# One encoder step with differential and latent attention and gated feed-forward

A Trainium2 kernel in Tile, and a series of changes to it. Each change is traced through the code, then its result is given.

The kernel runs one encoder layer over 64 sample, 16 meta and 512 prompt tokens, with float32 operands split into high and low float32r parts so that three matmuls stand for one product. The gate and up projections and all but the last block of the down projection use the seven-product scheme in `winograd`: ScalarE and VectorE split the weights, GpSimdE and VectorE form weight sums, TensorE accumulates into PSUM banks, and `take` copies or adds the banks into SBUF. In the last up call and in every down call that goes through `winograd`, `CHAIN` gives the order 1, 5, 6, 2, 7, 3, 4 and lets products with the same letter accumulate in one bank. Weight tiles, sums, operands and results sit in slots of the pools `fr`, `fw`, `fb`, `bc`, `yp` and `yy`, and a tile takes its slot at its first write. Tracked reads and writes of tiles order the engines, and a tile laid on the bytes of a closed pool waits for the last reader of what lay there.

## The inputs

The reference program's inputs, by name, type and shape:

~~~text
x_prompt: float32 [1, 512, 2048]
x_sample: float32 [1, 64, 2048]
cache_diff_k: float32 [1, 1, 128, 8, 2, 64]
cache_diff_v: float32 [1, 1, 128, 8, 128]
cache_mla_ckv: float32 [1, 1, 128, 256]
cache_mla_krope: float32 [1, 1, 128, 64]
meta_tokens: float32 [16, 2048]
rel_bias: float32 [32, 8]
norm_attn_g: float32 [1, 2048]
w_in: float32 [1, 2048, 3904]
diff_lambda: float32 [1, 4, 64]
diff_subln_g: float32 [1, 128]
mla_q_norm_g: float32 [1, 512]
mla_w_uq: float32 [1, 512, 1536]
mla_kv_norm_g: float32 [1, 256]
mla_w_ukv: float32 [1, 256, 2048]
w_out: float32 [1, 2048, 2048]
norm_ffn_g: float32 [1, 2048]
ffn_w_gate: float32 [1, 2048, 5632]
ffn_w_up: float32 [1, 2048, 5632]
ffn_w_down: float32 [1, 5632, 2048]
final_norm_g: float32 [2048]
~~~

## The kernel

This version passes the check below. Parts that the changes do not touch are left out, as marked.

~~~python
import math
from contextlib import ExitStack
import numpy as np
import concourse.bass as bass
import concourse.tile as tile
from concourse import mybir
from concourse._compat import with_exitstack
F32 = mybir.dt.float32
F32R = mybir.dt.float32r
AF = mybir.ActivationFunctionType
ALU = mybir.AluOpType
AX = mybir.AxisListType
PSUM = bass.MemoryType.PSUM
DRAM = bass.MemoryType.DRAM
P = 128
D = 2048
KC = D // P
SEQ, NM, NS, PAST = 512, 16, 64, 128
OWN = NS + NM
T = OWN + SEQ
TH = T // 2
TP = T + PAST
TQ = NS + SEQ
QH = TQ // 2
KEPT = ((0, NS, 0), (OWN, SEQ, NS))
TPH = TP // 2
H = 8
DH = 64
QL, KVL = 512, 256
FF = 5632
FC = FF // P
EPS = 1e-6
LAM_INIT = 0.8 - 0.6 * math.exp(-0.3 * 0)
MLA_SCALE = (128 + 64) ** -0.5
BIG = 2.0**100
NREL = 656
OFF_K, OFF_V, OFF_CQ, OFF_CKV, OFF_KR = 1024, 2048, 3072, 3584, 3840
WR_BUFS, WH_BUFS, Z_BUFS, OT_BUFS = 2, 2, 3, 4
class Streams:
    def __init__(self):
        self.now = 0.0
        self.live = []
        self.slots = {}
    def bank(self, name, bufs):
        self.slots[name] = [0.0] * bufs
    def take(self, name):
        free = self.slots[name]
        while not free or free[0] > self.now:
            yield max(free[0] - self.now, 0.01) if free else 0.1
        free.pop(0)
    def give(self, name, delay):
        self.slots[name].append(self.now + delay)
        self.slots[name].sort()
    def spawn(self, rank, gen, after=()):
        e = dict(rank=rank, gen=gen, ready=self.now, after=list(after), done=False)
        self.live.append(e)
        return e
# ... lines 58 to 76 left out
    def __init__(self, tc, streams):
        self.tc, self.streams, self.pe = tc, streams, tc.nc.tensor
    def matmul(self, out, lhsT, rhs, start, stop):
        n = int(np.prod(rhs.shape[1:]))
        self.streams.now += max(n, 256) * (0.00042 if rhs.dtype == F32R else 0.00168)
        self.tc.keep_in_program_order(self.pe.matmul(out, lhsT, rhs, start=start, stop=stop))
    def transpose(self, out, in_, identity):
        self.streams.now += 0.11
        self.tc.keep_in_program_order(self.pe.transpose(out, in_, identity))
# ... lines 86 to 93 left out
):
    nc = tc.nc
    V, S, G = nc.vector, nc.scalar, nc.gpsimd
    st = Streams()
    PE = OrderedTensorEngine(tc, st)
    cp = ctx.enter_context(tc.tile_pool(name="cp", bufs=1, reuse_waits="tile"))
    dp = ctx.enter_context(tc.tile_pool(name="dp", bufs=1, space=DRAM))
    wp_cm = tc.tile_pool(name="wp", bufs=2, side="right", reuse_waits="tile")
    wp = wp_cm.__enter__()
    S.preload_act_table_set("natural_log_exp_and_others")
    def load(dst, src):
        nc.sync.dma_start(dst, src)
    def store(dst, src):
        nc.sync.dma_start(dst, src)
    def const(name, shape, src):
        t = cp.tile(shape, F32, name=name)
        load(t, src)
        return t
    ident = const("ident", [P, P], c_ident)
    def f32(ap):
        return ap.bitcast(F32)
    def sub_lo(lo, src, hi):
        V.tensor_tensor(lo, src, f32(hi), op=ALU.subtract)
    def split(hi, lo, src):
        S.activation(hi, src, AF.Copy)
        sub_lo(lo, src, hi)
    def split_scaled(hi, lo, src, g):
        S.activation(hi, src, AF.Copy, scale=g)
        V.scalar_tensor_tensor(lo, src, g, f32(hi), op0=ALU.mult, op1=ALU.subtract)
    def rsqrt(r, v):
        S.activation(r, v, AF.Ln)
        S.activation(r, r, AF.Exp, scale=-0.5)
        V.tensor_tensor(v, v, r, op=ALU.mult)
        V.scalar_tensor_tensor(v, v, -0.5, r, op0=ALU.mult, op1=ALU.mult)
        V.scalar_tensor_tensor(r, v, 1.5, r, op0=ALU.add, op1=ALU.mult)
    def weights(src, kcs, cols, dup=False, pool=None):
        pool = pool or wp
        wr = pool.tile([P, kcs, cols], F32, name="wr", tag="wr", bufs=WR_BUFS)
# ... lines 132 to 137 left out
        wh = pool.tile([P, kcs, cols], F32R, name="wh", tag="wh", bufs=WH_BUFS)
        wl = pool.tile([P, kcs, cols], F32R, name="wl", tag="wl", bufs=WH_BUFS)
        split(wh, wl, wr)
        return wh, wl
    def mm3(outs, wh, wl, xh, xl, start, stop):
        n = len(outs)
        for p, (w, x) in enumerate(((wh, xh), (wh, xl), (wl, xh))):
            for i in range(n):
                PE.matmul(outs[i], w, x[i], start=start and p == 0, stop=stop and p == 2)
    def halves(ap):
        n = ap.shape[1] // 2
        return [ap[:, 0:n], ap[:, n:2 * n]]
    def half_rows(wsrc, hf, dup=False):
        return weights(wsrc[hf * 8 * P:(hf + 1) * 8 * P, :].rearrange("(k p) c -> p k c", p=P), 8, P, dup)
    def project(ps, wsrc, xs, dup=False, ready=None):
        for hf in range(2):
            wh, wl = ready[hf] if ready else half_rows(wsrc, hf, dup)
            for k in range(8):
                kc = hf * 8 + k
                mm3([ps[:, 0, 0:TH], ps[:, 1, 0:TH]], wh[:, k, :], wl[:, k, :],
                    halves(xs[kc][0]), halves(xs[kc][1]), kc == 0, kc == KC - 1)
                yield 0
    def meta_values(vm, src):
        S.activation(vm[64:80], src, AF.Copy)
        V.tensor_tensor(vm[32:48], src, f32(vm[64:80]), op=ALU.subtract)
        S.activation(vm[0:NM], f32(vm[64:80]), AF.Copy)
    def stack_own(v, src):
        S.activation(v[0:NS], src, AF.Copy)
        V.tensor_tensor(v[NS:P], src, f32(v[0:NS]), op=ALU.subtract)
    def probabilities_times_values(pt_b, p5, pm, vm, vkeys, vown, vpast, pool, tbank, pso, pace, done, bufs, transposed):
        def evac(name, src, rows, cols):
            hi = pool.tile([P, cols], F32R, name=name + "h", tag="pkh", bufs=bufs)
            lo = pool.tile([P, cols], F32R, name=name + "l", tag="pkl", bufs=bufs)
            split(hi[0:rows], lo[0:rows], src[0:rows, 0:cols])
            return hi, lo
        def times_values(n, p, c0):
            (vh, vl), (ph, pl) = vkeys[n], p
            for m, (a, b) in enumerate(((vh, ph), (vh, pl), (vl, ph))):
                PE.matmul(po[:, c0:512], a, b, start=False, stop=(n == 3 and m == 2))
        yield from st.take("po")
        po = pso.tile([P, 512], F32, name="po", tag="po")
# ... lines 179 to 216 left out
        p5h = pool.tile([P, 2, NS], F32R, name="p5h")
        p5l = pool.tile([P, 2, NS], F32R, name="p5l")
# ... lines 219 to 227 left out
        po5 = pso.tile([P, 512], F32, name="po", tag="po")
# ... lines 229 to 234 left out
    def ev(ps, n=TH):
        return ps[:, :, 0:n]
    def hv(t, n=T):
        return t[:, 0:n].rearrange("p (a b) -> p a b", a=2)
    xspill = dp.tile([KC, P, TQ], F32, name="xspill")
    x1spill = dp.tile([KC, P, TQ], F32, name="x1spill")
    x2spill = dp.tile([KC, P, TQ], F32, name="x2spill")
    opspill = dp.tile([FC // 2, P, 8, 2, QH], F32, name="opspill")
    mspill = dp.tile([KC, P, TQ], F32, name="mspill")
    trow = dp.tile([H, NREL], F32, name="trow")
    tsk = dp.tile([H, P, NREL], F32, name="tsk")
    def skewed(h, first, rows, cols):
        return bass.AP(tsk.tensor, tsk.offset + h * P * NREL + first, [[NREL - 1, rows], [1, cols]])
    with ExitStack() as ph:
        xp_cm = tc.tile_pool(name="xp", bufs=1, side="right", reuse_waits="tile")
        xp = xp_cm.__enter__()
        az = ph.enter_context(tc.tile_pool(name="az", bufs=1, reuse_waits="tile"))
        pj = ph.enter_context(tc.tile_pool(name="pj", bufs=2, space=PSUM, reuse_waits="tile"))
        pss = ExitStack()
        wide = pss.enter_context(tc.tile_pool(name="pss", bufs=2, space=PSUM, reuse_waits="tile"))
        second = {}
        def pjt():
            return pj.tile([P, 2, 512], F32, name="ps", tag="ps")
        def sbig(name="sp"):
            return wide.tile([P, 2, 512], F32, name=name, tag="sp")
        def sbank(name="sp"):
            return second["bank"].tile([P, 512], F32, name=name, tag="sp")
        def tbank(name="tp"):
            return pst.tile([P, 512], F32, name=name, tag="tp")
        def ztile(name="z"):
            return az.tile([P, T], F32, name=name, tag="z", bufs=Z_BUFS)
        xh = [xp.tile([P, T], F32R, name=f"xh{k}") for k in range(KC)]
        xl = [xp.tile([P, T], F32R, name=f"xl{k}") for k in range(KC)]
        xs1 = list(zip(xh, xl))
        rb = az.tile([P, T], F32, name="rb", tag="rb")
        lamv = az.tile([P, 2], F32, name="lamv")
        ones_r = cp.tile([P, P], F32R, name="ones")
# ... lines 272 to 275 left out
        with tc.tile_pool(name="xn", bufs=1, reuse_waits="tile") as xn:
            first_gain = xn.tile([KC, P], F32, name="first_gain")
            S.dma_start(first_gain, g_attn.rearrange("(c p) -> c p", p=P))
            ssp = az.tile([P, 6, 4], F32, name="ssp")
            V.memset(ssp, 1.0)
            junk = xn.tile([P, 512], F32, name="junk")
            xt_in = {}
            def load_x(cg):
                cs = slice(cg * 512, (cg + 1) * 512)
                for j in (0, 1, 2, 3, 5):
                    o, n = tok[j]
                    t = xn.tile([P, 1 + (j == 3), 512], F32, name="xn", tag=f"xn{j}", bufs=3)
# ... lines 288 to 315 left out
            def load_both(c, start):
                raw[c] = wp.tile([P, 8, P], F32, name="wr", tag="wr", bufs=WR_BUFS)
                for i, o in enumerate((0, OFF_K)):
                    start(raw[c][:, 4 * i:4 * i + 4],
                          w_in[c * 4 * P:(c + 1) * 4 * P, o:o + P].rearrange("(k p) c -> p k c", p=P))
            def split_both(c):
                wh = wp.tile([P, 8, P], F32R, name="wh", tag="wh", bufs=WH_BUFS)
                wl = wp.tile([P, 8, P], F32R, name="wl", tag="wl", bufs=WH_BUFS)
                split(wh, wl, raw[c])
                both[c] = wh, wl
# ... lines 326 to 344 left out
            lamt = xn.tile([P, 4, DH], F32, name="lamt")
# ... lines 346 to 349 left out
            gA = cp.tile([P, KC], F32, name="gA")
# ... lines 351 to 358 left out
            ss = az.tile([P, 6], F32, name="ss")
            rc = az.tile([P, 6], F32, name="rc")
# ... lines 361 to 363 left out
            lprod = xn.tile([P, 2, DH], F32, name="lprod")
            lsum = xn.tile([P, 2], F32, name="lsum")
# ... lines 366 to 373 left out
        pst = ph.enter_context(tc.tile_pool(name="pst", bufs=1, space=PSUM, reuse_waits="tile"))
        pso = ph.enter_context(tc.tile_pool(name="pso", bufs=1, space=PSUM, reuse_waits="tile"))
        psv = pss.enter_context(tc.tile_pool(name="psv", bufs=1, space=PSUM, reuse_waits="tile"))
        zl = ph.enter_context(tc.tile_pool(name="zl", bufs=1, reuse_waits="tile"))
        zx = ph.enter_context(tc.tile_pool(name="zx", bufs=1, reuse_waits="tile"))
        ap_cm = tc.tile_pool(name="ap", bufs=1, reuse_waits="tile")
        ap = ap_cm.__enter__()
        qs = [[[ap.tile([P, T], F32R, name=f"q{i}{c}{s}") for s in "hl"] for c in range(2)] for i in range(2)]
        pt_b = [ap.tile([P, NM + P * (b + 1)], F32, name=f"p{b}") for b in range(4)]
        pmt = ap.tile([80, 512], F32R, name="pm")
        vmt = [ap.tile([80, P], F32R, name=f"vm{i}") for i in range(2)]
        for t in [pmt] + vmt:
            G.memset(f32(t), 0.0)
        p5 = ap.tile([P, 2 * P], F32, name="p5")
        G.memset(p5, 0.0)
        def natural(src32, dst_p, dst_s, keep):
# ... lines 390 to 393 left out
            na = ap.tile([P, 4, P], F32, name="na", tag="na")
# ... lines 395 to 401 left out
            nb = ap.tile([OWN, P], F32, name="nb", tag="nb")
# ... lines 403 to 407 left out
        def keys(h, z, kk):
            c = slice(h * P, (h + 1) * P)
            ck = ap.tile([P, P], F32, name="ck", tag="ck", bufs=2)
# ... lines 411 to 420 left out
        def stack_keys(kk, cols, src):
            for c in range(2):
                S.activation(kk[c][half[c], cols], src[half[c]], AF.Copy)
                V.tensor_tensor(kk[c][half[1 - c], cols], src[half[c]], f32(kk[c][half[c], cols]), op=ALU.subtract)
        def twin_queries(q, z):
            for c in range(2):
                qh, ql = q[c]
                S.activation(qh[half[c]], z[half[c]], AF.Copy)
                V.tensor_tensor(ql[half[c]], z[half[c]], f32(qh[half[c]]), op=ALU.subtract)
                S.activation(qh[half[1 - c]], z[half[c]], AF.Copy)
                V.tensor_tensor(ql[half[1 - c]], z[half[c]], f32(qh[half[c]]), op=ALU.subtract)
        def values(h, z, vh, vl):
            c = slice(h * P, (h + 1) * P)
            cv = ap.tile([P, P], F32, name="cv", tag="ck", bufs=2)
# ... lines 435 to 437 left out
            def keep(na, nb):
                split(vh[:, 1:5, :], vl[:, 1:5, :], na)
                stack_own(vh[:, 0, :], nb[0:NS])
                meta_values(vmt[h % 2], nb[NS:OWN])
# ... lines 442 to 444 left out
        gT = cp.tile([P, rows], F32, name="gT")
        gF, gE, gq, gkv, g08 = (gT[:, a:b] for a, b in ((0, 16), (16, 32), (32, 36), (36, 38), (38, 39)))
        def skew(h):
            G.dma_start(tsk[h], trow[h:h + 1, :].to_broadcast([P, NREL]))
        def diff_attend(h, kk, vh, vl):
            if h + 2 < H:
                skew(h + 2)
            bias = ap.tile([P, 528], F32, name="bias")
            load(bias, skewed(h, 127, P, 528))
            G.memset(bias[0:64, 464:528], -BIG)
            bias5 = ap.tile([NS, P + NS], F32, name="bias5")
            load(bias5, skewed(h, 399, NS, P + NS))
            yield 3.0
            for b in range(5):
                ls = ap.tile([P, 2], F32, name="ls", tag="ls", bufs=4)
# ... lines 460 to 463 left out
                for c in range(2):
                    nm = ap.tile([P, 2], F32, name="nm", tag="nm", bufs=4)
                    e = ap.tile([P, 528], F32, name="e", tag="e", bufs=3)
# ... lines 467 to 492 left out
            o32 = zx.tile([P, TQ], F32, name="o32", tag="o32")
# ... lines 494 to 498 left out
            sq = ap.tile([P, TQ], F32, name="sq")
            r = ap.tile([P, TQ], F32, name="r")
            S.activation(sq, o32, AF.Square)
            sqh = ap.tile([P, TQ], F32R, name="sqh", tag="pkh", bufs=2)
            sql = ap.tile([P, TQ], F32R, name="sql", tag="pkl", bufs=2)
# ... lines 504 to 524 left out
        qsum = zx.tile([P, T], F32, name="qsum", tag="qsum")
        keyed, turned, projected = (dict(done=False) for _ in range(3))
        def projections():
            def taken():
                yield from st.take("ps")
                return pjt()
            def queries(h, ps):
                z = ztile()
                V.scalar_tensor_tensor(hv(z), ev(ps), DH ** -0.5, hv(rb), op0=ALU.mult, op1=ALU.mult)
                st.give("ps", 2.0)
                twin_queries(qs[h % 2], z)
            def new_keys(h, ps):
                z = ztile()
                V.tensor_tensor(hv(z), ev(ps), hv(rb), op=ALU.mult)
                st.give("ps", 2.0)
                kk[h % 2] = [ap.tile([P, TP], F32R, name=f"kk{c}", bufs=2) for c in range(2)]
                stack_keys(kk[h % 2], slice(PAST, TP), z)
                nat[2 * h] = st.spawn(0, keys(h, z, kk[h % 2]))
            def bias_table():
                oh = [zl.tile([32, NREL // 2], F32, name=f"oh{i}", tag=f"zl{i}") for i in range(2)]
                trs = [zl.tile([H, NREL // 2], F32, name=f"trs{i}", tag=f"zl{2 + i}") for i in range(2)]
                rbt = zl.tile([32, H], F32, name="rbt", tag="zl4")
                gains = zl.tile([P, P], F32, name="gains", tag="zl5")
# ... lines 548 to 559 left out
                banks = [tbank("ptr"), pso.tile([P, 512], F32, name="ptr", tag="po")]
# ... lines 561 to 573 left out
            def first_rows():
# ... lines 575 to 577 left out
                banks = [tbank("prb"), pso.tile([P, 512], F32, name="prb", tag="po")]
# ... lines 579 to 593 left out
            for h in range(H):
# ... lines 595 to 605 left out
                else:
                    ps = psv.tile([P, 2, 512], F32, name="ps")
# ... lines 608 to 616 left out
                else:
                    pss.close()
                    second["bank"] = pss.enter_context(tc.tile_pool(name="psb", bufs=2, space=PSUM, reuse_waits="tile"))
                vh = ap.tile([P, 6, P], F32R, name="vh", bufs=2)
                vl = ap.tile([P, 6, P], F32R, name="vl", bufs=2)
# ... lines 622 to 625 left out
            for i in (4, 5, 6, 0, 1, 2, 3):
# ... lines 627 to 635 left out
                zs[i] = (zx if i == 6 else zl).tile([P, T], F32, name=f"zl{i}", tag=f"zl{i}")
# ... lines 637 to 663 left out
        def second_part():
            yield [keyed]
            ap_cm.__exit__(None, None, None)
            mx = second["mx"] = ph.enter_context(tc.tile_pool(name="mx", bufs=1, reuse_waits="tile"))
            for name, shape, src in (("rot", [P, P], c_rot), ("cos", [P, T], c_cos), ("sin", [P, T], c_sin)):
                second[name] = mx.tile(shape, F32, name=name)
                G.dma_start(second[name], src)
            cn = mx.tile([P, 2, P], F32, name="cn")
            load(cn, cache_ckv.rearrange("p (a c) -> p a c", a=2))
            rn = mx.tile([P, 2, 64], F32, name="rn")
            for i in range(2):
                load(rn[:, i, :], cache_kr)
            second["rk"] = [mx.tile([P, TP], F32R, name=f"rk{s}") for s in "hl"]
            second["c"] = [mx.tile([P, 2, TP], F32R, name=f"c{s}") for s in "hl"]
            second["kr"] = mx.tile([P, T], F32, name="kr")
            mo = ph.enter_context(tc.tile_pool(name="mo", bufs=1, reuse_waits="tile"))
            mixh.extend(mo.tile([P, TQ], F32R, name=f"mxh{h}") for h in range(H))
            mixl.extend(mo.tile([P, TQ], F32R, name=f"mxl{h}") for h in range(H))
# ... lines 682 to 691 left out
            aq.append(ph.enter_context(tc.tile_pool(name="aq", bufs=1, side="right", reuse_waits="tile")))
# ... lines 693 to 696 left out
            shared["pm"] = aq[0].tile([80, 512], F32R, name="pm")
            shared["vm"] = aq[0].tile([80, 2 * P], F32R, name="vm")
            shared["p5"] = [aq[0].tile([P, 2 * P], F32, name=f"p5{i}") for i in range(2)]
# ... lines 700 to 702 left out
        def mix_operand(h, src):
            S.activation(mixh[h], src, AF.Copy)
            V.tensor_tensor(mixl[h], src, f32(mixh[h]), op=ALU.subtract)
        def rope(dst, z):
            t = ztile("t")
            for i in range(2):
                c = slice(i * TH, (i + 1) * TH)
                yield from st.take("sp")
                pr = sbank("pr")
                PE.matmul(pr[:, 0:TH], second["rot"], z[:, c], start=True, stop=True)
                V.tensor_tensor(t[:, c], pr[:, 0:TH], second["sin"][:, c], op=ALU.mult)
                st.give("sp", 2.2)
            G.tensor_tensor(dst, z, second["cos"], op=ALU.mult)
            V.tensor_tensor(dst, dst, t, op=ALU.add)
        def latents(cn, rn):
# ... lines 718 to 734 left out
            for j in range(5):
# ... lines 736 to 741 left out
                nn = mx.tile([P, 320], F32, name="nn", bufs=2)
# ... lines 743 to 755 left out
        def query_latents():
            cqh = [aq[0].tile([P, T], F32R, name=f"cqh{i}") for i in range(4)]
            cql = [aq[0].tile([P, T], F32R, name=f"cql{i}") for i in range(4)]
# ... lines 759 to 763 left out
            second["rsq"] = rsq = az.tile([P, T], F32, name="rsq", tag="rb")
# ... lines 765 to 775 left out
        def mix_out():
            for i in range(KC):
# ... lines 778 to 785 left out
                x = zx.tile([P, T], F32, name="xo", tag="zl6" if i % 2 else "qsum")[:, 0:TQ]
# ... lines 787 to 815 left out
        def feed():
            if not small:
                return
            src, shape = small.pop(0)
            wr = second["mx"].tile(shape, F32, name="mr", tag="mr", bufs=2)
            for k in range(shape[1]):
                load(wr[:, k], src[:, k])
            wh = second["mx"].tile(shape, F32R, name="mh", tag="mh", bufs=2)
            wl = second["mx"].tile(shape, F32R, name="ml", tag="ml", bufs=2)
            split(wh, wl, wr)
            ready.append((wh, wl))
        def rotary_queries(j):
# ... lines 828 to 835 left out
            for i in range(2):
                if j % 2:
                    rq.append(aq[0].tile([P, T], F32R, name=f"rq{i}"))
                else:
                    rq.append(zl.tile([P, T], F32R, name=f"rq{i}", tag=f"zl{4 + i}"))
# ... lines 841 to 844 left out
        def pair_values(j):
            wh, wl = ready.pop(0)
            ch, cl = second["c"]
            vh = aq[0].tile([P, 6, 2 * P], F32R, name="vh")
            vl = aq[0].tile([P, 6, 2 * P], F32R, name="vl")
# ... lines 850 to 864 left out
        def queries_keys(h):
            z = yield from q_project(*ready.pop(0), "zn")
            feed()
            qnh = zl.tile([P, T], F32R, name="qnh", tag=f"zl{h % 2}")
            qnl = zl.tile([P, T], F32R, name="qnl", tag=f"zl{2 + h % 2}")
# ... lines 870 to 881 left out
            kmh = aq[0].tile([P, TP], F32R, name="kmh", bufs=2)
            kml = aq[0].tile([P, TP], F32R, name="kml", bufs=2)
# ... lines 884 to 887 left out
        def latent_attend(h, qn, km):
            i = h % 2
            pb = [aq[0].tile([P, NM + P * (b + 1)], F32, name=f"p{b}", bufs=2) for b in range(4)]
            p5 = shared["p5"][i]
            yield 2.0
            for b in range(5):
# ... lines 894 to 898 left out
                nm = aq[0].tile([P, 2], F32, name="nm", tag="nm", bufs=4)
                ls = aq[0].tile([P, 2], F32, name="ls", tag="ls", bufs=4)
                e = aq[0].tile([P, 528], F32, name="e", tag="e", bufs=2)
# ... lines 902 to 913 left out
                for m, (l, r) in enumerate(cuts):
                    S.activation(e[0:n, l:r], sps[m][0:n, 0:r - l], AF.Exp, bias=nm[0:n, 0:1], scale=1.0,
                                 accum_out=ls[0:n, m:m + 1])
                    st.give("sp", 2.4 + 0.002 * (r - l))
                if len(cuts) > 1:
                    V.tensor_tensor(ls[0:n, 0:1], ls[0:n, 0:1], ls[0:n, 1:2], op=ALU.add)
                ls = ls[:, 0:1]
# ... lines 921 to 930 left out
            o32 = zx.tile([P, TQ], F32, name="o32", tag="o32")
# ... lines 932 to 936 left out
        att2 = [None] * H
        scored2 = [dict(done=False) for _ in range(H)]
        valued = [dict(done=False) for _ in range(H // 2)]
        rotary = [None] * (H // 2)
        def heads():
# ... lines 942 to 959 left out
    PE = nc.tensor
    wp_cm.__exit__(None, None, None)
    def pool(name, side="left"):
        cm = tc.tile_pool(name=name, bufs=1, side=side, reuse_waits="tile")
        return cm.__enter__(), lambda: cm.__exit__(None, None, None)
    bc, close_bc = pool("bc", "right")
    rw, close_rw = pool("rw", "right")
    rb2 = rw.tile([P, TQ], F32, name="rb2")
    sq2 = rw.tile([P, TQ], F32, name="sq2")
    operands = {}
    ORDER = (1, 2, 4, 5, 6, 3, 7)
    CHAIN = ((1, "a"), (5, "b"), (6, "a"), (2, "c"), (7, "a"), (3, "b"), (4, "a"))
    WIDE = ((1, "a"), (2, "c"), (4, "d"), (5, "b"), (6, "a"), (3, "b"), (7, "a"))
    def operand(m, p, src):
        hl = bc.tile([P, 2, QH], F32R, name=f"b{p}_{m}")
        hi, lo = hl[:, 0], hl[:, 1]
        S.activation(hi, src, AF.Copy)
        V.tensor_tensor(lo, src, f32(hi), op=ALU.subtract)
        operands[m, p] = (hi, lo)
    def quarters(b1, b2):
        return b1[:, 0:QH], b1[:, QH:TQ], b2[:, 0:QH], b2[:, QH:TQ]
    def token_operands(pool, m, b1, b2):
        b11, b12, b21, b22 = quarters(b1, b2)
        def sum_tile():
            return pool.tile([P, QH], F32, name="bs", tag="bs", bufs=2)
# ... lines 985 to 988 left out
        t = sum_tile()
        G.tensor_tensor(t, b12, b11, op=ALU.subtract)
        operand(m, 5, t)
        yield
        G.tensor_tensor(t, b22, t, op=ALU.subtract)
        operand(m, 6, t)
        yield
        G.tensor_tensor(t, b21, t, op=ALU.subtract)
        operand(m, 4, t)
        yield
        operand(m, 3, b22)
        yield
        t = sum_tile()
        G.tensor_tensor(t, b22, b12, op=ALU.subtract)
        operand(m, 7, t)
        yield
    def load_raw(pool, src, r0, nk, c0, bufs, tag="raw", start=load):
        r = pool.tile([P, nk, 256], F32, name="raw", tag=tag, bufs=bufs)
        start(r, src[r0:r0 + nk * P, c0:c0 + 256].rearrange("(k p) c -> p k c", p=P))
        return r
    pm = ctx.enter_context(tc.tile_pool(name="pm", bufs=8, space=PSUM, reuse_waits="tile"))
    def pmt():
        return pm.tile([P, 512], F32, name="m", tag="m")
    def winograd(wpool, spool, raws, slots, take, banks=None, engine=V, step=lambda: None, stag=("ws", 3),
                 chain=()):
        first, last = not banks, take is not None
        banks = {} if banks is None else banks
        def split_weights(n, srcs):
            wh = wpool.tile([P, n, P], F32R, name="wh", tag="wh", bufs=2)
            wl = wpool.tile([P, n, P], F32R, name="wl", tag="wl", bufs=2)
            k = 0
            for s in srcs:
                split(wh[:, k:k + s.shape[1], :], wl[:, k:k + s.shape[1], :], s)
                k += s.shape[1]
            return wh, wl
        def subtotal(n, engine, op, xs, ys):
            w = spool.tile([P, n, P], F32, name="ws", tag=stag[0], bufs=stag[1])
            k = 0
            for i in range(max(len(xs), len(ys))):
                m = min(x[i].shape[1] for x in (xs, ys) if len(x) > i)
                pick = lambda z: z[i] if len(z) > i and z[i].shape[1] == m else z[0][:, k:k + m, :]
                engine.tensor_tensor(w[:, k:k + m, :], pick(xs), pick(ys), op=op)
                k += m
            return w
        vs = [r.rearrange("p (m t) (f c) -> p t f m c", t=2, f=2) for r in raws]
        n = sum(v.shape[3] for v in vs)
        a11, a12, a21, a22 = ([v[:, t, f] for v in vs] for f in range(2) for t in range(2))
        sums = {}
        def lhs(p):
            if p in (1, 2, 4):
                return split_weights(n, {1: a11, 2: a12, 4: a22}[p])
            if p == 5:
                s = sums[1] = subtotal(n, G, ALU.add, a21, a22)
            elif p == 6:
                s = sums[2] = subtotal(n, engine, ALU.subtract, [sums[1]], a11)
            elif p == 3:
                s = subtotal(n, V, ALU.subtract, a12, [sums[2]])
            else:
                s = subtotal(n, G, ALU.subtract, a11, a21)
            return split_weights(n, [s])
        shared = {}
        for p, name in chain or [(p, p) for p in ORDER]:
            new = name not in shared
            if first:
                shared[name] = banks[p] = shared[name] if not new else pmt()[:, 0:QH]
            wh, wl = lhs(p)
            for k in range(n):
                hi, lo = operands[slots[k], p]
                for x in (hi, lo):
                    PE.matmul(banks[p], wh[:, k, :], x, start=first and new and k == 0 and x is hi, stop=False,
                              skip_group_check=not new)
            for k in range(n):
                hi, lo = operands[slots[k], p]
                PE.matmul(banks[p], wl[:, k, :], hi, start=False, stop=last and k == n - 1,
                          skip_group_check=not new)
            if last:
                take(p, banks)
            step()
    ma, close_ma = pool("ma", "right")
    mx, close_mx = pool("mx")
    mixh, mixl = [], []
    for h in range(H):
        m = ma.tile([P, TQ], F32, name="x", tag="x", bufs=3)
        load(m, mspill[8 + h])
        mixh.append(mx.tile([P, TQ], F32R, name=f"mh{h}"))
        mixl.append(mx.tile([P, TQ], F32R, name=f"ml{h}"))
        split(mixh[h], mixl[h], m)
    ws = {}
    def fetch(n):
        if n < 2 * KC:
            i, r0 = n // 2, 1024 + n % 2 * 512
            ws[n] = weights(w_out[r0:r0 + 512, i * P:(i + 1) * P].rearrange("(k p) c -> p k c", p=P), 4, P, pool=ma)
    for n in range(2):
        fetch(n)
    for i in range(KC):
        x = ma.tile([P, TQ], F32, name="x", tag="x", bufs=3)
        load(x, x1spill[i])
        ps = [pmt()[:, 0:QH] for _ in range(2)]
        for hf in range(2):
            wh, wl = ws.pop(2 * i + hf)
            for k in range(4):
                mm3(ps, wh[:, k, :], wl[:, k, :],
                    halves(mixh[4 * hf + k]), halves(mixl[4 * hf + k]), hf + k == 0, hf + k == 4)
            fetch(2 * i + hf + 2)
        for xi, pi in zip(halves(x), ps):
            V.tensor_tensor(xi, xi, pi, op=ALU.add)
        xg = ma.tile([P, TQ], F32, name="xg", tag="xg", bufs=2)
# ... lines 1096 to 1098 left out
        else:
            G.tensor_tensor(rb2, x, x, op=ALU.mult)
            G.tensor_tensor(sq2, sq2, rb2, op=ALU.add)
        store(x2spill[i], x)
        if i % 2:
            for _ in token_operands(ma, i // 2, xe, xg):
                pass
        xe = xg
        if i == 2:
            raw0 = load_raw(rw, w_gate, 0, 8, 0, 1)
    close_mx()
    fr, close_fr = pool("fr")
    fw, close_fw = pool("fw")
    banks0 = {}
    winograd(fw, ma, [raw0], range(4), None, banks0, stag=("wr", WR_BUFS))
    close_ma()
    fb, close_fb = pool("fb", "right")
    def squad(dtype=F32):
        return fr.tile([P, 4, QH], dtype, name="s", tag="s", bufs=1)
    def combined(c11, c12, c21, c22, chain):
        s4 = None if chain else squad()
        s = {}
        copied = {1: c11, 5: c22, 6: c12, 4: c21}
        added = {2: (c11,), 7: (c22,) if chain is CHAIN else (c22, c21), 3: (c12,)}
        def take_sums(p, banks):
            if p in copied:
                S.activation(copied[p], banks[p], AF.Copy)
            else:
                for c in added[p]:
                    V.tensor_tensor(c, c, banks[p], op=ALU.add)
        if chain:
            return take_sums
        def take(p, banks):
            if p == 1:
                s[1] = s4[:, 0]
                S.activation(s[1], banks[1], AF.Copy)
            elif p == 6:
                s[2] = s4[:, 1]
                V.tensor_tensor(s[2], s[1], banks[6], op=ALU.add)
                V.tensor_tensor(c12, s[2], banks[5], op=ALU.add)
            elif p == 3:
                V.tensor_tensor(c12, c12, banks[3], op=ALU.add)
            elif p == 7:
                V.tensor_tensor(s[2], s[2], banks[7], op=ALU.add)
                V.tensor_tensor(c22, s[2], banks[5], op=ALU.add)
                V.tensor_tensor(c21, s[2], banks[4], op=ALU.add)
            elif p == 2:
                V.tensor_tensor(c11, s[1], banks[2], op=ALU.add)
        return take
    def builder(m0, count, plain, by_product=False):
        places = {1: 0, 2: 1, 4: 2, 5: 3} if plain else {1: 0, 2: 2, 3: 3, 5: 4, 6: 5, 4: 6, 7: 7}
        todo = [(m, p) for m in range(m0, m0 + count) for p in places]
        if by_product:
            order = [p for p, _ in CHAIN]
            todo.sort(key=lambda mp: order.index(mp[1]))
        for m, p in todo:
            hl = bc.tile([P, 2, QH], F32R, name=f"b{p}_{m % 8}")
            load(f32(hl), opspill[m, :, places[p]])
            operands[m % 8, p] = hl[:, 0], hl[:, 1]
            yield
    def spill_operands(m, parts):
        for first, src in parts:
            hi = squad(F32R)
            for k in range(4):
                S.activation(hi[:, k], src[:, k], AF.Copy)
                V.tensor_tensor(src[:, k].bitcast(F32R), src[:, k], f32(hi[:, k]), op=ALU.subtract)
                yield
            store(opspill[m, :, first:first + 4, 0], f32(hi))
            store(opspill[m, :, first:first + 4, 1], src)
    def token_norm():
        for i in range(2):
            pq = pmt()
            PE.matmul(pq[:, 0:QH], ones, sq2[:, i * QH:(i + 1) * QH], start=True, stop=True)
            V.tensor_scalar(sq2[:, i * QH:(i + 1) * QH], pq[:, 0:QH], 1.0 / D, EPS, op0=ALU.mult, op1=ALU.add)
        rsqrt(rb2, sq2)
        yield
    def gated(g):
        for f in range(2):
            V.tensor_tensor(g[:, f, :], g[:, f, :], rb2, op=ALU.mult)
            S.activation(g[:, f, :], g[:, f, :], AF.Silu)
            G.tensor_tensor(g[:, f, :], g[:, f, :], rb2, op=ALU.mult)
    blocks = [4, 4, 4, 4, 4, 2]
    turn = 0
    norm = token_norm()
    spilling = iter(())
    start = builder(0, blocks[0], False, True)
    for u in range(FC // 2):
        out = {}
        for which, wsrc in (("g", w_gate), ("u", w_up)):
            first = turn == 0
            raws = []
            for hf in range(2):
                if turn:
                    rp, bufs = (rw, 1) if turn % 3 == 0 else (fr, 2)
                    raws.append(load_raw(rp, wsrc, hf * 1024, 8, u * 256, bufs))
                turn += 1
            c = fb.tile([P, 2, TQ], F32, name="c", tag="c" + which, bufs=2)
            chain = () if first else CHAIN if u == FC // 2 - 1 and which == "u" else WIDE
            take = combined(*quarters(c[:, 0, :], c[:, 1, :]), chain)
            if u == FC // 2 - 1 and which == "u":
                raw_down = load_raw(fr, w_down, 0, 2 * blocks[0], 0, 2, start=G.dma_start)
            products = [0]
            def step():
                products[0] += 1
                if which == "u" or products[0] > 4:
                    next(spilling, None)
                if u == 0 and which == "u":
                    next(norm, None)
                if u == FC // 2 - 1 and which == "u":
                    if products[0] < 5:
                        for _ in range(blocks[0]):
                            next(start, None)
            if first:
                winograd(fw, fb, raws, range(4, 8), take, banks0, step=step)
            else:
                winograd(fw, fb, raws, range(8), take, step=step, chain=chain)
            out[which] = c
            if u and which == "g":
                gated(c)
# ... lines 1218 to 1222 left out
        parts = [(0, w.rearrange("p f (h c) -> p (f h) c", h=2))]
        if u < FC // 2 - blocks[-1]:
            b11, b12, b21, b22 = quarters(w[:, 0, :], w[:, 1, :])
            t = g.rearrange("p f (h c) -> p (f h) c", h=2)
            G.tensor_tensor(t[:, 0, :], b12, b11, op=ALU.subtract)
            G.tensor_tensor(t[:, 1, :], b22, t[:, 0, :], op=ALU.subtract)
            G.tensor_tensor(t[:, 2, :], b21, t[:, 1, :], op=ALU.subtract)
            G.tensor_tensor(t[:, 3, :], b22, b12, op=ALU.subtract)
            parts.append((4, t))
        for _ in spilling:
            pass
        spilling = spill_operands(u, parts)
    for _ in spilling:
        pass
    close_fb()
    close_rw()
    close_fw()
    yp, close_yp = pool("yp", "right")
    for tag, dtype, bufs in (("wh", F32R, 2), ("ot", F32, OT_BUFS), ("wl", F32R, 2), ("ws", F32, 3)):
        yp.tile([P, 4, P], dtype, name=tag, tag=tag, bufs=bufs)
    yy, close_yy = pool("yy", "right")
    y = [yy.tile([P, TQ], F32, name=f"y{i}") for i in reversed(range(KC))][::-1]
    def plain_rows(m0, n, d, hs, slots, done):
        banks = {(f, h): pmt()[:, 0:QH] for f in range(2) for h in hs}
        r = load_raw(fr, w_down, m0 * 256, 2 * n, d * 256, 2)
        for g in range(0, n, 2):
            for f in range(2):
                wh = yp.tile([P, 4, P], F32R, name="wh", tag="wh", bufs=2)
                wl = yp.tile([P, 4, P], F32R, name="wl", tag="wl", bufs=2)
                split(wh, wl, r[:, 2 * g:2 * g + 4, f * P:(f + 1) * P])
                for k in range(4):
                    m = slots[g + k // 2]
                    ops = [operands[m, ((1, 2), (4, 5))[k % 2][h]] for h in hs]
                    mm3([banks[f, h] for h in hs], wh[:, k, :], wl[:, k, :], [o[0] for o in ops],
                        [o[1] for o in ops], g + k == 0, g + k == n + 1)
        for f in range(2):
            for h in hs:
                c = y[2 * d + f][:, h * QH:(h + 1) * QH]
                V.tensor_tensor(c, c, banks[f, h], op=ALU.add)
                done(2 * d + f, h)
    def down_rows(m0, n, d, slots, step):
        raws = [load_raw(fr, w_down, m0 * 256, 2 * n, d * 256, 2) if m0 + d else raw_down]
        y11, y12, y21, y22 = quarters(y[2 * d], y[2 * d + 1])
        parts = {1: (y11,), 5: (y22,), 6: (y12,), 2: (y11,), 7: (y22,), 3: (y12,), 4: (y21,)}
        def take(p, banks):
            for c in parts[p]:
                V.tensor_tensor(c, c, banks[p], op=ALU.add)
        winograd(yp, yp, raws, slots, take, step=step, chain=CHAIN)
    tok = [[(0, NS), (NS, P), (192, 96)], [(QH, P), (416, P), (544, 32)]]
    sqs = {}
    s4 = squad()
    def squares(i, h):
        c = y[i][:, h * QH:(h + 1) * QH]
        if i == 0:
            sqs[h] = s4[:, h]
            G.tensor_tensor(sqs[h], c, c, op=ALU.mult)
        else:
            t = s4[:, 2 + i % 2]
            G.tensor_tensor(t, c, c, op=ALU.mult)
            G.tensor_tensor(sqs[h], sqs[h], t, op=ALU.add)
        S.activation(c, c, AF.Copy, scale=gE[:, i:i + 1])
    def finish(h, ahead):
        groups = [(q, j) for q in range(4) for j in range(3)]
        def turned(q, j):
            o, n = tok[h][j]
            ps = pmt()
            for k in range(4):
                PE.transpose(ps[0:n, k * P:(k + 1) * P], y[q * 4 + k][:, o:o + n], ident)
            return ps
# ... lines 1292 to 1296 left out
        vc = yp.tile([P, 3], F32, name=f"vc{h}")
        rc = yp.tile([P, 3], F32, name=f"rc{h}")
        V.memset(vc, 1.0)
        for j, (o, n) in enumerate(tok[h]):
            PE.matmul(pc[0:n, 2 * j:2 * j + 2], sqs[h][:, o - h * QH:o - h * QH + n], ones[:, 0:2],
                      start=True, stop=True)
# ... lines 1303 to 1305 left out
        for i, (q, j) in enumerate(groups):
            o, n = tok[h][j]
            ps = held.pop(0) if held else turned(q, j)
            ot = yp.tile([P, 4, P], F32, name="ot", tag="ot", bufs=OT_BUFS).rearrange("p a b -> p (a b)")
            if i % 2:
# ... lines 1311 to 1319 left out
    first = 0
    for bi, n in enumerate(blocks):
        slots = [(first + k) % 8 for k in range(n)]
        if bi + 1 < len(blocks):
            build = builder(first + n, blocks[bi + 1], bi + 2 == len(blocks))
            def step():
                if bi == 0:
                    for _ in range(blocks[0]):
                        next(start, None)
                next(build, None)
            for d in range(KC // 2):
                if bi == 0:
                    for i in (2 * d, 2 * d + 1):
                        load(y[i], x2spill[i])
                down_rows(first, n, d, slots, step)
            for _ in build:
                pass
        else:
            before = iter(())
            for h in range(2):
                for d in range(KC // 2):
                    plain_rows(first, n, d, (h,), slots, squares)
                    if d:
                        for _ in range(2):
                            next(before, None)
                before = finish(h, 5 * h)
            for _ in before:
                pass
        first += n
    close_yy()
# ... lines 1350 to 1352 left out
BUCKET_STARTS = (8, 12, 16, 23, 32, 46, 64, 91)
def bucket(rel):
    n = abs(rel)
    b = n if n < 8 else 7 + sum(n >= s for s in BUCKET_STARTS)
    return b + (16 if rel > 0 else 0)
def shape_constants():
    onehot = np.zeros((32, NREL), np.float32)
    for i in range(NREL):
        onehot[bucket(i - 527), i] = 1.0
    pos = np.concatenate([PAST + np.arange(NS), np.arange(NM), NM + np.arange(SEQ)]).astype(np.float32)
    half = 32
    inv = np.float32(10000.0) ** (-np.arange(half, dtype=np.float32) / np.float32(half))
    ang = pos[None, :] * np.tile(inv.astype(np.float32), 4)[:, None]
    cos, sin = np.cos(ang).astype(np.float32), np.sin(ang).astype(np.float32)
    rot = np.zeros((P, P), np.float32)
    for base in (0, 64):
        for i in range(half):
            rot[base + half + i, base + i] = -1.0
            rot[base + i, base + half + i] = 1.0
    return [onehot, cos, sin, rot, np.eye(P, dtype=np.float32)]
_INS = {
    "x_prompt": (SEQ, D), "x_sample": (NS, D), "cache_diff_k": (PAST, 1024), "cache_diff_v": (PAST, 1024),
# ... lines 1375 to 1379 left out
_OUTS = [
# ... lines 1381 to 1386 left out
_CONSTS = ["onehot", "cos", "sin", "rot", "ident", "kmask", "qmask"]
def kernel(**inputs):
# ... lines 1389 to 1392 left out
    def add(name, a):
        arrays[name] = a
        args.append(nc.dram_tensor(name, a.shape, mybir.dt.from_np(a.dtype), kind="ExternalInput").ap())
    for name, shape in _INS.items():
        add(f"in_{name}", np.ascontiguousarray(inputs[name]).reshape(shape))
    for name, a in zip(_CONSTS, shape_constants()):
        add(f"c_{name}", a)
    for i, (shape, _) in enumerate(_OUTS):
        args.append(nc.dram_tensor(f"out_{i}", shape, F32, kind="ExternalOutput").ap())
    with tile.TileContext(nc) as tc:
        encoder_step(tc, *args)
    r = run_bass_kernel_spmd(nc, [arrays], core_ids=[0])
    return tuple(np.asarray(r.results[0][f"out_{i}"]).reshape(full) for i, (_, full) in enumerate(_OUTS))
~~~

## The check

Each version is built for the chip and then run in the instruction-level simulator with its race detector on. The run must end, and the outputs must be finite and agree with the reference within bounds. A version can fail by a data race (a PSUM bank conflict among them), a semaphore race, a deadlock, NaN or inf, wrong values, a read of memory that it has not written, or a refusal by the build. The simulator fills memory that was never written with NaN and refuses most reads of bytes that still belong to an earlier tile. Tile gives a tile its slot at its first write; tiles of one tag take their slots in the order in which the code first writes them, while other ready work may be reordered; a deadlock over slots is found when the kernel is built.

## Change 1, to the kernel above

~~~diff
--- before.py
+++ after.py
@@ -1010,7 +1010,7 @@
     def pmt():
         return pm.tile([P, 512], F32, name="m", tag="m")
     def winograd(wpool, spool, raws, slots, take, banks=None, engine=V, step=lambda: None, stag=("ws", 3),
-                 chain=()):
+                 chain=(), made=None):
         first, last = not banks, take is not None
         banks = {} if banks is None else banks
         def split_weights(n, srcs):
@@ -1035,6 +1035,10 @@
         a11, a12, a21, a22 = ([v[:, t, f] for v in vs] for f in range(2) for t in range(2))
         sums = {}
         def lhs(p):
+            if made and p in made:
+                if p == 5:
+                    sums[1] = subtotal(n, G, ALU.add, a21, a22)
+                return made[p]
             if p in (1, 2, 4):
                 return split_weights(n, {1: a11, 2: a12, 4: a22}[p])
             if p == 5:
@@ -1181,6 +1185,9 @@
     turn = 0
     norm = token_norm()
     spilling = iter(())
+    made = {}
+    def down_part(t, f):
+        return raw_down.rearrange("p (m t) (f c) -> p t f m c", t=2, f=2)[:, t, f]
     start = builder(0, blocks[0], False, True)
     for u in range(FC // 2):
         out = {}
@@ -1208,11 +1215,19 @@
                     if products[0] < 5:
                         for _ in range(blocks[0]):
                             next(start, None)
+                    if products[0] == 6:
+                        made["sum"] = fb.tile([P, 8, P], F32, name="ws", tag="ws", bufs=3)[:, 0:4]
+                        G.tensor_tensor(made["sum"], down_part(0, 1), down_part(1, 1), op=ALU.add)
             if first:
                 winograd(fw, fb, raws, range(4, 8), take, banks0, step=step)
             else:
                 winograd(fw, fb, raws, range(8), take, step=step, chain=chain)
             out[which] = c
+            if u == FC // 2 - 1 and which == "u":
+                for p, src in ((1, down_part(0, 0)), (5, made["sum"])):
+                    wh, wl = (fw.tile([P, 8, P], F32R, name=n, tag=n, bufs=2)[:, 0:4] for n in ("wh", "wl"))
+                    split(wh, wl, src)
+                    made[p] = wh, wl
             if u and which == "g":
                 gated(c)
         g, w = out["g"], out["u"]
@@ -1267,7 +1282,7 @@
         def take(p, banks):
             for c in parts[p]:
                 V.tensor_tensor(c, c, banks[p], op=ALU.add)
-        winograd(yp, yp, raws, slots, take, step=step, chain=CHAIN)
+        winograd(yp, yp, raws, slots, take, step=step, chain=CHAIN, made=None if m0 + d else made)
     tok = [[(0, NS), (NS, P), (192, 96)], [(QH, P), (416, P), (544, 32)]]
     sqs = {}
     s4 = squad()
~~~

The weight splits for products 1 and 5 of the first down-projection call are now made at the end of the last up-projection unit and handed to `winograd` through `made`. Two things are to be checked: whether the `wh` and `wl` tiles from `fw` keep their bytes until the matmuls read them after `close_fw()`, and whether `down_part` selects the same quarters as `a11`, `a21` and `a22`.

`fw` has two slots for `wh` and two for `wl`. The loop `for p, src in ((1, down_part(0, 0)), (5, made["sum"])):` fills both pairs, behind the tiles of products 3 and 4, whose matmuls need nothing from `made`. After `close_fw()` the readers left are the product 1 and product 5 matmuls of the first down call. They need `made[p]`, operands in `bc`, loaded in the first two steps of the last up call, and the banks `"a"` and `"b"`; product 5 is in `"b"`, so it does not wait for `take` to add product 1 into `y11`. A `yp` or `yy` tile on those bytes waits for these matmuls, while they wait for no `yp` or `yy` tile, so the bytes hold without a circle. `made["sum"]` is last read by `split(wh, wl, src)`, before `close_fb()`.

The generator for `a11, a12, a21, a22` has `f` outer and `t` inner, so (t, f) is (0,0), (1,0), (0,1), (1,1). `down_part` uses the same rearrangement of `raw_down`. Hence `down_part(0, 0)` is `a11`, and the sum is `a21` plus `a22`, each `[P, 4, P]`.

Verdict: it passes the check.

Result: the version passed the check.

## Change 2, on top of change 1

~~~diff
--- before.py
+++ after.py
@@ -1215,7 +1215,7 @@
                     if products[0] < 5:
                         for _ in range(blocks[0]):
                             next(start, None)
-                    if products[0] == 6:
+                    if products[0] == 5:
                         made["sum"] = fb.tile([P, 8, P], F32, name="ws", tag="ws", bufs=3)[:, 0:4]
                         G.tensor_tensor(made["sum"], down_part(0, 1), down_part(1, 1), op=ALU.add)
             if first:
~~~

The sum `made["sum"]` is now formed one product earlier, in the step after the fifth product of the last up-projection unit. Two things are to be checked: whether the three `ws` slots of `fb` still serve `made["sum"]` and the later subtotal for product 3 while `sums[2]` is live, and whether `raw_down` is loaded before `G.tensor_tensor` reads it.

In the last up call `CHAIN` runs 1, 5, 6, 2, 7, 3, 4, so the fifth step follows product 7. The `ws` tiles of `fb` are then first written in the order product 5, product 6, product 7, `made["sum"]`, product 3. The first is done once it has been split and `sums[2]` has been formed from it, so `made["sum"]` takes its slot. Product 6's tile is `sums[2]` and stays live until product 3's subtotal reads it. Product 7's tile is done once split into `wh` and `wl`, and that split waits for its subtotal and for earlier matmuls, not for `made["sum"]` or product 3. Product 3 takes this third slot. Three slots therefore carry the five tiles, with `sums[2]` and `made["sum"]` both kept.

`raw_down` is loaded by `G.dma_start` ahead of this `winograd` call. Of 88 turns, 85 and 86 use `fr` and 84 and 87 use `rw`, so `raw_down` takes turn 85's slot, freed by the gate products of the same unit. The addition reads the loaded tile and is held for its transfer; nothing before it waits on `made["sum"]`.

Verdict: it passes the check.

Result: the version passed the check.

## Change 3, on top of change 2

~~~diff
--- before.py
+++ after.py
@@ -1217,7 +1217,7 @@
                             next(start, None)
                     if products[0] == 5:
                         made["sum"] = fb.tile([P, 8, P], F32, name="ws", tag="ws", bufs=3)[:, 0:4]
-                        G.tensor_tensor(made["sum"], down_part(0, 1), down_part(1, 1), op=ALU.add)
+                        G.tensor_tensor(made["sum"], down_part(1, 0), down_part(1, 1), op=ALU.add)
             if first:
                 winograd(fw, fb, raws, range(4, 8), take, banks0, step=step)
             else:
~~~

The first input of the addition that forms `made["sum"]` becomes `down_part(1, 0)` instead of `down_part(0, 1)`. Two things are to be checked: whether `made["sum"]` equals the sum of `a21` and `a22` that product 5 of `CHAIN` requires, and whether the `ws` tile taken in `fb` at that step leaves a slot for the subtotal of product 3.

The generator for `a11, a12, a21, a22` has `f` outer and `t` inner over `v[:, t, f]`, so `a12` is (t, f) = (1, 0), `a21` is (0, 1) and `a22` is (1, 1). `down_part(1, 0)` is thus `a12`, and `made["sum"]` becomes `a12` plus `a22`. `lhs(5)` rebuilds `sums[1]` from `a21` and `a22`, which keeps product 6 right, but returns `made[5]`, split from the wrong sum. The shapes agree at `[P, 4, P]`, so nothing is refused.

The `ws` tile is taken exactly as in the version it starts from: it follows product 7, uses product 5's slot, and leaves product 7's slot for product 3. That place holds.

Product 5 goes to bank `"b"`, off by the whole product of `a12` minus `a21` with its operand. `take` adds the bank to `y22`; product 3 then accumulates in the same bank, which `take` adds to `y12`. With `d` = 0 these are columns 288 to 575 of `y[1]` and `y[0]`. The first 64 columns are sample tokens, so prompt rows 224 to 511 come out wrong in features 0 to 255, and the sums of squares that `finish` takes from `sqs` for these rows carry the error too.

Verdict: it gives wrong values.

Result: the version gave wrong values.

~~~text
output 0 (1, 512, 2048): relative error 1.527e-01 (under 2e-2 is asked for); farthest at (0, 426, 236): 23.284404754638672 for 2.9988763332366943
output 1 (1, 64, 2048): relative error 1.512e-05 (under 2e-2 is asked for); farthest at (0, 58, 1952): -5.844160079956055 for -5.845984935760498
output 2 (1, 1, 528, 8, 2, 64): relative error 4.545e-07 (under 2e-2 is asked for); farthest at (0, 0, 195, 0, 1, 39): 0.5155215859413147 for 0.5155304074287415
output 3 (1, 1, 528, 8, 128): relative error 4.547e-07 (under 2e-2 is asked for); farthest at (0, 0, 138, 2, 7): -8.000276565551758 for -8.000267028808594
output 4 (1, 1, 528, 256): relative error 4.536e-07 (under 2e-2 is asked for); farthest at (0, 0, 89, 180): -4.878246307373047 for -4.878255844116211
[cut]
~~~
